# A change to a kernel

A Trainium2 kernel in Tile. Each change is traced through the code before it is run; then its result is given, and at the end why.

## The inputs

From the reference program:

~~~python
D_MODEL = 2048
BATCH = 1
SEQ = 256
DEPTH = 1
N_MIXERS = 3
N_MEM = 256
NORM_EPS = 1e-6
SSD_EXPAND = 2
SSD_INNER = SSD_EXPAND * D_MODEL
SSD_HEADDIM = 64
SSD_HEADS = SSD_INNER // SSD_HEADDIM
SSD_STATE = 128
SSD_GROUPS = 8
SSD_CONV = 4
SSD_CHUNK = 128
SSD_CONV_DIM = SSD_INNER + 2 * SSD_GROUPS * SSD_STATE
SSD_IN_DIM = SSD_INNER + SSD_CONV_DIM + 2 * SSD_HEADS
DT_MIN = 1e-3
DT_MAX = 1e-1
MLSTM_HEADS = 8
MLSTM_QK_DIM = D_MODEL // 2
MLSTM_V_DIM = D_MODEL
MLSTM_QK_HEAD = MLSTM_QK_DIM // MLSTM_HEADS
MLSTM_V_HEAD = MLSTM_V_DIM // MLSTM_HEADS
MLSTM_CHUNK = 128
MLSTM_IN_DIM = 2 * MLSTM_QK_DIM + 2 * MLSTM_V_DIM + 4 * MLSTM_HEADS
RG_WIDTH = D_MODEL
RG_BLOCKS = 8
RG_BLOCK_DIM = RG_WIDTH // RG_BLOCKS
RG_CONV = 4
RG_C = 8.0
RG_A_MIN = 0.9
RG_A_MAX = 0.999
XA_HEADS = 4
XA_HEAD_DIM = D_MODEL // XA_HEADS
FFN_DIM = 5632
FFN_CONV = 3
kernel_name = "bidir_hybrid_ssd_mlstm_rglru_trunk"
~~~

The reference program's inputs, by name, type and shape:

~~~text
x: float32 [1, 256, 2048]
mem: float32 [1, 256, 2048]
mem_norm: float32 [2048]
mix_norm: float32 [1, 2048]
xattn_norm: float32 [1, 2048]
xattn_wq: float32 [1, 2048, 2048]
xattn_wkv: float32 [1, 2048, 4096]
xattn_wo: float32 [1, 2048, 2048]
ffn_norm: float32 [1, 2048]
ffn_w_up: float32 [1, 2048, 11264]
ffn_conv_w: float32 [1, 3, 5632]
ffn_conv_b: float32 [1, 5632]
ffn_w_down: float32 [1, 5632, 2048]
ssd_w_in: float32 [1, 2048, 10368]
ssd_conv_w: float32 [1, 4, 6144]
ssd_conv_b: float32 [1, 6144]
ssd_dt_bias: float32 [1, 2, 64]
ssd_a_log: float32 [1, 2, 64]
ssd_d_skip: float32 [1, 64]
ssd_norm: float32 [1, 4096]
ssd_w_out: float32 [1, 4096, 2048]
mlstm_w_in: float32 [0, 2048, 6176]
mlstm_gate_bias: float32 [0, 4, 8]
mlstm_head_norm: float32 [0, 2048]
mlstm_w_out: float32 [0, 2048, 2048]
rglru_w_in: float32 [0, 2048, 4096]
rglru_conv_w: float32 [0, 4, 2048]
rglru_conv_b: float32 [0, 2048]
rglru_gate_w: float32 [0, 2, 8, 256, 512]
rglru_gate_b: float32 [0, 2, 8, 512]
rglru_lambda: float32 [0, 2, 2048]
rglru_w_out: float32 [0, 2048, 2048]
final_norm: float32 [2048]
~~~

## The kernel

This version passes the check below.

~~~python
from contextlib import ExitStack
import concourse.bass as bass
import concourse.tile as tile
from concourse import mybir
from concourse.masks import make_identity
from concourse._compat import with_exitstack
F32 = mybir.dt.float32
F32R = mybir.dt.float32r
AF = mybir.ActivationFunctionType
ALU = mybir.AluOpType
AX = mybir.AxisListType
P = 128
T = 256
D = 2048
INNER = 4096
GROUPS = 8
FFN = 5632
EPS = 1e-6
HEAD_SCALE = 512.0 ** -0.5
PARAM_WIDTHS = [
    ("g_mix", 16), ("g_xa", 16), ("g_ffn", 16), ("g_mem", 16), ("g_ssd", 32), ("dskip", 32),
    ("conv_w", 192), ("conv_b", 48), ("fconv_w", 132), ("fconv_b", 44), ("dt_bias", 1), ("a_log", 1),
]
PARAM_AT = {}
_at = 0
for _n, _w in PARAM_WIDTHS:
    PARAM_AT[_n] = _at
    _at += _w
NPARAM = _at
@with_exitstack
def kernel_body(
    ctx: ExitStack,
    tc: tile.TileContext,
    x: bass.AP,
    mem: bass.AP,
    params: bass.AP,
    final_norm: bass.AP,
    w_in: bass.AP,
    w_out: bass.AP,
    wq: bass.AP,
    wkv: bass.AP,
    wo: bass.AP,
    w_up: bass.AP,
    w_down: bass.AP,
    out: bass.AP,
):
    nc = tc.nc
    const = ctx.enter_context(tc.tile_pool(name="const", bufs=1))
    dram = ctx.enter_context(tc.tile_pool(name="dram", bufs=1, space=bass.MemoryType.DRAM))
    ring_raw = ctx.enter_context(tc.tile_pool(name="ring_raw", bufs=5))
    ring = ctx.enter_context(tc.tile_pool(name="ring", bufs=4))
    unit_pool = ctx.enter_context(tc.tile_pool(name="unit_pool", bufs=11))
    ps_g = ctx.enter_context(tc.tile_pool(name="ps_g", bufs=2, space=bass.MemoryType.PSUM))
    ps_m = ctx.enter_context(tc.tile_pool(name="ps_m", bufs=4, space=bass.MemoryType.PSUM))
    def sb(pool, shape, tag, dtype=F32, **kw):
        return pool.tile(shape, dtype, tag=tag, name=tag, **kw)
    def psum_g():
        return sb(ps_g, [P, 2, 512], "psg")
    def psum_m():
        return sb(ps_m, [P, 512], "psm")
    par = sb(const, [P, NPARAM], "par")
    nc.gpsimd.dma_start(out=par, in_=params)
    def pcol(name, i=0):
        c = PARAM_AT[name] + i
        return par[:, c:c + 1]
    ident = sb(const, [P, P], "ident")
    make_identity(nc, ident)
    ones = sb(const, [P, P], "ones")
    nc.gpsimd.memset(ones, 1.0)
    tri = sb(const, [P, 2, P], "tri")
    nc.gpsimd.memset(tri, 1.0)
    nc.gpsimd.affine_select(out=tri[:, 0, :], in_=tri[:, 0, :], compare_op=ALU.is_ge, fill=0.0,
                            base=0, pattern=[[1, P]], channel_multiplier=-1)
    nc.gpsimd.affine_select(out=tri[:, 1, :], in_=tri[:, 1, :], compare_op=ALU.is_ge, fill=0.0,
                            base=0, pattern=[[-1, P]], channel_multiplier=1)
    def new_unit():
        both = sb(unit_pool, [P, 4, 2, T], "unit", F32R)
        return both[:, :, 0, :], both[:, :, 1, :], both
    def split_scaled(unit, j, src, gcol):
        hi, lo, _ = unit
        nc.scalar.activation(out=hi[:, j, :], in_=src, func=AF.Identity, scale=gcol)
        nc.vector.scalar_tensor_tensor(out=lo[:, j, :], in0=src, scalar=gcol,
                                       in1=hi[:, j, :].bitcast(F32), op0=ALU.mult, op1=ALU.subtract)
    def split_plain(hi, lo, src):
        nc.scalar.copy(out=hi, in_=src)
        nc.vector.tensor_tensor(out=lo, in0=src, in1=hi.bitcast(F32), op=ALU.subtract)
    def load_raw(wv, k0, cols):
        width = sum(n for _, n in cols)
        kc = 1024 // width
        raw = sb(ring_raw, [P, kc, width], "raw")
        at = 0
        for c0, n in cols:
            nc.sync.dma_start(out=raw[:, :, at:at + n], in_=wv[:, k0:k0 + kc, c0:c0 + n])
            at += n
        return raw
    def load_weights(wv, k0, cols, raw=None):
        width = sum(n for _, n in cols)
        kc = 1024 // width
        if raw is None:
            raw = load_raw(wv, k0, cols)
        hi = sb(ring, [P, kc, width], "w_hi", F32R)
        lo = sb(ring, [P, kc, width], "w_lo", F32R)
        split_plain(hi, lo, raw)
        return hi, lo
    def kview(w):
        return w.rearrange("(kt p) n -> p kt n", p=P)
    def gemm_feat(units, wv, cols, k_first=0, first_raw=None):
        width = sum(n for _, n in cols)
        nft = width // P
        kc = 1024 // width
        nk = 4 * len(units)
        ps = psum_g()
        banks = [ps[:, b, :] for b in range((nft + 1) // 2)]
        for k0 in range(0, nk, kc):
            hi, lo = load_weights(wv, k_first + k0, cols, first_raw if k0 == 0 else None)
            for kk in range(kc):
                kt = k0 + kk
                uh = units[kt // 4][0][:, kt % 4, :]
                ul = units[kt // 4][1][:, kt % 4, :]
                for ft in range(nft):
                    dst = banks[ft // 2][:, (ft % 2) * T:(ft % 2 + 1) * T]
                    wh = hi[:, kk, ft * P:(ft + 1) * P]
                    wl = lo[:, kk, ft * P:(ft + 1) * P]
                    first = kt == 0 and ft % 2 == 0
                    last = kt == nk - 1 and (ft % 2 == 1 or ft == nft - 1)
                    nc.tensor.matmul(dst, wh, uh, start=first, stop=False, skip_group_check=True)
                    nc.tensor.matmul(dst, wh, ul, start=False, stop=False, skip_group_check=True)
                    nc.tensor.matmul(dst, wl, uh, start=False, stop=last, skip_group_check=True)
        return banks
    def gemm_feat_wide(units, wv, c0, dst):
        nk = 4 * len(units)
        ps = psum_g()
        for k0 in range(0, nk, 4):
            hi, lo = load_weights(wv, k0, [(c0, 2 * P)])
            for kk in range(4):
                kt = k0 + kk
                unit = units[kt // 4]
                for ft in range(2):
                    fs = slice(ft * P, (ft + 1) * P)
                    nc.tensor.matmul(ps[:, ft, :], hi[:, kk, fs], unit[2][:, kt % 4].rearrange("p s t -> p (s t)"),
                                     start=(kt == 0), stop=False, skip_group_check=True)
                    nc.tensor.matmul(ps[:, ft, :T], lo[:, kk, fs], unit[0][:, kt % 4, :], start=False,
                                     stop=(kt == nk - 1), skip_group_check=True)
        nc.scalar.copy(out=dst, in_=ps[:, :, T:])
        nc.vector.tensor_tensor(out=dst, in0=ps[:, :, :T], in1=dst, op=ALU.add)
    def gemm_tok(units, wv, c0, k_first=0):
        nk = 4 * len(units)
        banks = [psum_m() for _ in range(2)]
        for k0 in range(0, nk, 2):
            hi, lo = load_weights(wv, k_first + k0, [(c0, 512)])
            order = [(0, 0), (0, 1), (1, 0), (1, 1)]
            if k0 == nk - 2:
                order = [(0, 0), (1, 0), (0, 1), (1, 1)]
            for kk, tt in order:
                kt = k0 + kk
                uh = units[kt // 4][0][:, kt % 4, tt * P:(tt + 1) * P]
                ul = units[kt // 4][1][:, kt % 4, tt * P:(tt + 1) * P]
                nc.tensor.matmul(banks[tt], uh, hi[:, kk, :], start=(kt == 0), stop=False)
                nc.tensor.matmul(banks[tt], uh, lo[:, kk, :], start=False, stop=False)
                nc.tensor.matmul(banks[tt], ul, hi[:, kk, :], start=False, stop=(kt == nk - 1))
        return banks
    def two(bank):
        return bank.rearrange("p (j t) -> p j t", t=T)
    def rows2(r):
        return r.unsqueeze(1).broadcast_to([P, 2, T])
    def add_square(pool, acc, src2, first):
        if first:
            nc.scalar.activation(out=acc, in_=src2, func=AF.Square)
        else:
            sq = sb(pool, [P, 2, T], "sq")
            nc.scalar.activation(out=sq, in_=src2, func=AF.Square)
            nc.vector.tensor_tensor(out=acc, in0=acc, in1=sq, op=ALU.add)
    def rsqrt_mean(pool, dst, total, n, tags=("rs_v", "rs_s")):
        shape = [dst.shape[0], dst.shape[1]]
        v = sb(pool, shape, tags[0])
        s = sb(pool, shape, tags[1])
        nc.vector.tensor_scalar(out=v, in0=total, scalar1=1.0 / n, scalar2=EPS, op0=ALU.mult, op1=ALU.add)
        nc.scalar.activation(out=s, in_=v, func=AF.Sqrt)
        nc.vector.reciprocal(out=dst, in_=s)
        nc.vector.tensor_tensor(out=v, in0=v, in1=dst, op=ALU.mult)
        nc.vector.tensor_tensor(out=v, in0=v, in1=s, op=ALU.add)
        nc.vector.tensor_scalar(out=v, in0=v, scalar1=0.5, scalar2=None, op0=ALU.mult)
        nc.vector.reciprocal(out=dst, in_=v)
    def inv_rms(pool, acc, dst, n, tags=("rs_v", "rs_s")):
        ps = psum_m()
        nc.tensor.matmul(ps[:, :T], ones, acc[:, 0, :], start=True, stop=False)
        nc.tensor.matmul(ps[:, :T], ones, acc[:, 1, :], start=False, stop=True)
        rsqrt_mean(pool, dst, ps[:, :T], n, tags)
    r_mix = sb(const, [P, T], "r_mix")
    r_ssd = sb(const, [P, T], "r_ssd")
    xT_d = sb(dram, [P, 16, T], "xT_d")
    cum_d = sb(dram, [2, P, P], "cum_d")
    ecum_d = sb(dram, [P, P], "ecum_d")
    w_in_v = kview(w_in)
    units_mix = [new_unit() for _ in range(4)]
    with tc.tile_pool(name="xin", bufs=1) as xin:
        xt = [sb(xin, [P, D], f"x{tt}") for tt in range(2)]
        dt_w = []
        for q4 in range(4):
            if q4 == 2:
                dt_w.append(load_raw(w_in_v, 0, [(10240, P)]))
            for tt in range(2):
                nc.sync.dma_start(out=xt[tt][:, q4 * 512:(q4 + 1) * 512],
                                    in_=x[tt * P:(tt + 1) * P, q4 * 512:(q4 + 1) * 512])
        ss = sb(xin, [P, 2, 4], "x_ss")
        for u in range(4):
            stage = sb(xin, [P, 4, T], "x_stage", bufs=2)
            for jj in range(2):
                ps = psum_m()
                for j in range(2):
                    kt = u * 4 + jj * 2 + j
                    for tt in range(2):
                        nc.tensor.transpose(out=ps[:, j * T + tt * P:j * T + (tt + 1) * P],
                                            in_=xt[tt][:, kt * P:(kt + 1) * P], identity=ident)
                for j in range(2):
                    split_scaled(units_mix[u], jj * 2 + j, two(ps)[:, j, :], pcol("g_mix", u * 4 + jj * 2 + j))
                nc.vector.tensor_copy(out=stage[:, jj * 2:jj * 2 + 2, :], in_=two(ps))
            nc.sync.dma_start(out=xT_d[:, u * 4:(u + 1) * 4, :], in_=stage)
        dt_bank = gemm_feat(units_mix, w_in_v, [(10240, P)], first_raw=dt_w[0])[0]
        for q4 in range(4):
            for tt in range(2):
                junk = sb(xin, [P, 512], "x_junk")
                nc.scalar.activation(out=junk, in_=xt[tt][:, q4 * 512:(q4 + 1) * 512], func=AF.Square,
                                     accum_out=ss[:, tt, q4:q4 + 1])
        tot = sb(xin, [P, 2], "x_tot")
        r_x = sb(xin, [P, 2], "r_x")
        nc.vector.tensor_reduce(out=tot, in_=ss, axis=AX.X, op=ALU.add)
        rsqrt_mean(xin, r_x, tot, D)
        ps = psum_m()
        for tt in range(2):
            rb = sb(xin, [P, P], "r_b", bufs=2)
            nc.vector.tensor_scalar(out=rb, in0=ones, scalar1=r_x[:, tt:tt + 1], scalar2=None, op0=ALU.mult)
            nc.tensor.matmul(ps[:, tt * P:(tt + 1) * P], rb, ident, start=(tt == 0), stop=(tt == 1), skip_group_check=True)
        nc.vector.tensor_copy(out=r_mix, in_=ps[:, :T])
    dt_tok = sb(const, [P, 2, P], "dt_tok")
    ncum_tok = sb(const, [P, 2, P], "ncum_tok")
    dx_tok = sb(const, [P, 2, 64], "dx_tok")
    units_y = []
    with tc.tile_pool(name="ssd", bufs=1) as ssd:
        acc_y = sb(ssd, [P, 2, T], "acc_y")
        room = [sb(ssd, [P, 8, T], "r"), sb(ssd, [P, 4, T], "t2", bufs=2)]
        pieces = [room[0][:, i, :] for i in range(8)] + [room[1][:, i, :] for i in range(4)]
        xr = pieces[0]
        nc.vector.tensor_tensor(out=xr, in0=dt_bank[:, :T], in1=r_mix, op=ALU.mult)
        nc.vector.tensor_scalar(out=xr, in0=xr, scalar1=pcol("dt_bias"), scalar2=None, op0=ALU.add)
        ex = pieces[1]
        nc.scalar.activation(out=ex, in_=xr, func=AF.Abs)
        nc.scalar.activation(out=ex, in_=ex, func=AF.Exp, scale=-1.0)
        w1 = pieces[2]
        nc.vector.tensor_scalar(out=w1, in0=ex, scalar1=1.0, scalar2=None, op0=ALU.add)
        lw = pieces[3]
        nc.scalar.activation(out=lw, in_=w1, func=AF.Ln)
        nc.vector.tensor_scalar(out=w1, in0=w1, scalar1=-1.0, scalar2=None, op0=ALU.add)
        eq = pieces[4]
        nc.vector.tensor_scalar(out=eq, in0=w1, scalar1=0.0, scalar2=None, op0=ALU.is_equal)
        nc.vector.tensor_tensor(out=w1, in0=w1, in1=eq, op=ALU.add)
        nc.vector.reciprocal(out=w1, in_=w1)
        nc.vector.tensor_tensor(out=lw, in0=lw, in1=w1, op=ALU.mult)
        nc.vector.tensor_tensor(out=lw, in0=lw, in1=eq, op=ALU.add)
        nc.vector.tensor_tensor(out=lw, in0=lw, in1=ex, op=ALU.mult)
        dtT = pieces[5]
        nc.vector.scalar_tensor_tensor(out=dtT, in0=xr, scalar=0.0, in1=lw, op0=ALU.max, op1=ALU.add)
        a_neg = sb(const, [P, 1], "a_neg")
        nc.scalar.activation(out=a_neg, in_=pcol("a_log"), func=AF.Exp)
        nc.vector.tensor_scalar(out=a_neg, in0=a_neg, scalar1=-1.0, scalar2=None, op0=ALU.mult)
        laT = pieces[6]
        nc.vector.tensor_scalar(out=laT, in0=dtT, scalar1=a_neg, scalar2=None, op0=ALU.mult)
        la_tok = pieces[7].rearrange("p (c l) -> p c l", l=P)
        for src, dst in ((dtT, dt_tok), (laT, la_tok)):
            ps = psum_m()
            for c in range(2):
                nc.tensor.transpose(out=ps[:, c * P:(c + 1) * P], in_=src[:, c * P:(c + 1) * P], identity=ident)
            nc.vector.tensor_copy(out=dst.rearrange("p c h -> p (c h)"), in_=ps[:, :T])
        cumT = pieces[8].rearrange("p (c l) -> p c l", l=P)
        for c in range(2):
            ps = psum_m()
            nc.tensor.matmul(ps[:, :T], la_tok[:, c, :], tri.rearrange("p d l -> p (d l)"), start=True, stop=True)
            nc.vector.tensor_copy(out=cumT[0:64, c, :], in_=ps[0:64, 0:P])
            nc.vector.tensor_copy(out=cumT[64:128, c, :], in_=ps[64:128, P:2 * P])
            nc.sync.dma_start(out=cum_d[c], in_=cumT[:, c, :])
        dec = pieces[9][:, :P]
        for c, end in ((0, P - 1), (1, 0)):
            rows = slice(c * 64, (c + 1) * 64)
            nc.vector.tensor_scalar(out=dec[rows], in0=cumT[rows, c, :], scalar1=cumT[rows, c, end:end + 1],
                                    scalar2=None, op0=ALU.subtract)
            nc.scalar.activation(out=dec[rows], in_=dec[rows], func=AF.Exp, scale=-1.0)
            nc.vector.tensor_tensor(out=dec[rows], in0=dec[rows], in1=dtT[rows, c * P:(c + 1) * P], op=ALU.mult)
        ps = psum_m()
        for c in range(2):
            nc.tensor.transpose(out=ps[:, c * P:(c + 1) * P], in_=cumT[:, c, :], identity=ident)
        nc.vector.tensor_scalar(out=ncum_tok.rearrange("p c h -> p (c h)"), in0=ps[:, :T], scalar1=-1.0,
                                scalar2=None, op0=ALU.mult)
        ecum = pieces[10][:, :P]
        for c in range(2):
            rows = slice((1 - c) * 64, (2 - c) * 64)
            nc.scalar.activation(out=ecum[rows], in_=cumT[rows, c, :], func=AF.Exp)
        nc.sync.dma_start(out=ecum_d, in_=ecum)
        ps = psum_m()
        nc.tensor.transpose(out=ps[:, :P], in_=dec, identity=ident)
        nc.vector.tensor_copy(out=dx_tok.rearrange("p c h -> p (c h)"), in_=ps[:, :P])
        def conv_silu(banks, f0s, dst):
            for b, bank in enumerate(banks):
                s = sb(ssd, [P, 2, T], "cv_s", bufs=2)
                nc.vector.tensor_tensor(out=s, in0=two(bank), in1=rows2(r_mix), op=ALU.mult)
                a = dst[:, 2 * b:2 * b + 2, :]
                for j in range(2):
                    f = f0s[2 * b + j]
                    w = lambda t: pcol("conv_w", f * 4 + t)
                    nc.scalar.activation(out=a[:, j, :], in_=s[:, j, :], func=AF.Identity, scale=w(2), bias=pcol("conv_b", f))
                    for tap, off in ((0, 2), (1, 1)):
                        nc.vector.scalar_tensor_tensor(out=a[:, j, off:], in0=s[:, j, :T - off], scalar=w(tap),
                                                       in1=a[:, j, off:], op0=ALU.mult, op1=ALU.add)
                    nc.vector.scalar_tensor_tensor(out=a[:, j, :T - 1], in0=s[:, j, 1:], scalar=w(3),
                                                   in1=a[:, j, :T - 1], op0=ALU.mult, op1=ALU.add)
                nc.scalar.activation(out=a, in_=a, func=AF.Silu)
        def project(g):
            xs = sb(ssd, [P, 4, T], "xs", bufs=2)
            conv_silu(gemm_feat(units_mix, w_in_v, [(INNER + g * 512, 512)]), [g * 4 + j for j in range(4)], xs)
            bc = sb(ssd, [P, 2, T], "bc", bufs=2)
            conv_silu(gemm_feat(units_mix, w_in_v, [(2 * INNER + g * P, P), (2 * INNER + 1024 + g * P, P)]),
                      [32 + g, 40 + g], bc)
            return xs, bc
        def project_z(g):
            sz = sb(ssd, [P, 4, T], "sz")
            for b, bank in enumerate(gemm_feat(units_mix, w_in_v, [(g * 512, 512)])):
                nc.vector.tensor_tensor(out=sz[:, 2 * b:2 * b + 2, :], in0=two(bank), in1=rows2(r_mix), op=ALU.mult)
                nc.scalar.activation(out=sz[:, 2 * b:2 * b + 2, :], in_=sz[:, 2 * b:2 * b + 2, :], func=AF.Silu)
            return sz
        ecum_v = ecum_d.rearrange("(d g j q) l -> g q d j l", d=2, g=GROUPS, q=2)
        cum_v = cum_d.rearrange("c (d g h) l -> c g d h l", d=2, g=GROUPS)
        def scan_group(g, xs, bc, sz):
            hs = slice(g * 8, (g + 1) * 8)
            er = sb(ssd, [P, 2, 4, P], "er")
            for q in range(2):
                for d in range(2):
                    nc.sync.dma_start(out=er[q * 64:(q + 1) * 64, d], in_=ecum_v[g, q, d].partition_broadcast(64))
            xs_tok = sb(ssd, [P, 2, 512], "xs_tok")
            xsd = sb(ssd, [P, 2, 512], "xsd")
            for c in range(2):
                ps = psum_m()
                for j in range(4):
                    nc.tensor.transpose(out=ps[:, j * P:(j + 1) * P], in_=xs[:, j, c * P:(c + 1) * P], identity=ident)
                nc.scalar.copy(out=xs_tok[:, c, :], in_=ps)
                nc.vector.tensor_tensor(out=xsd[:, c, :].rearrange("p (h f) -> p h f", f=64),
                                        in0=ps.rearrange("p (h f) -> p h f", f=64),
                                        in1=dx_tok[:, c, hs].unsqueeze(2).broadcast_to([P, 8, 64]), op=ALU.mult)
            b_tok = sb(ssd, [P, 2, P], "b_tok")
            ps = psum_m()
            for c in range(2):
                nc.tensor.transpose(out=ps[:, c * P:(c + 1) * P], in_=bc[:, 0, c * P:(c + 1) * P], identity=ident)
            nc.scalar.copy(out=b_tok.rearrange("p c n -> p (c n)"), in_=ps[:, :T])
            st = sb(ssd, [P, 2, 512], "st")
            for c in range(2):
                ps = psum_m()
                nc.tensor.matmul(ps, b_tok[:, c, :], xsd[:, c, :], start=True, stop=True)
                nc.scalar.copy(out=st[:, c, :], in_=ps)
            for c in range(2):
                cl = slice(c * P, (c + 1) * P)
                r = sb(ssd, [P, 2, 8, P], "r")
                nc.sync.dma_start(out=r, in_=cum_v[c, g].partition_broadcast(P))
                ps_cb = psum_m()
                nc.tensor.matmul(ps_cb[:, :P], bc[:, 0, cl], bc[:, 1, cl], start=True, stop=True)
                cb = sb(ssd, [P, 2, P], "cb")
                nc.vector.tensor_tensor(out=cb, in0=ps_cb[:, :P].unsqueeze(1).broadcast_to([P, 2, P]), in1=tri, op=ALU.mult)
                t1 = r[:, 0]
                t2 = sb(ssd, [P, 8, P], "t2", bufs=2)
                for h in range(8):
                    hf, hb = g * 8 + h, 64 + g * 8 + h
                    nc.scalar.activation(out=t1[:, h, :], in_=t1[:, h, :], func=AF.Identity, bias=ncum_tok[:, c, hf:hf + 1])
                    nc.vector.scalar_tensor_tensor(out=t1[:, h, :], in0=r[:, 1, h, :], scalar=ncum_tok[:, c, hb:hb + 1],
                                                   in1=t1[:, h, :], op0=ALU.add, op1=ALU.min)
                nc.scalar.activation(out=t1, in_=t1, func=AF.Exp)
                for h in range(8):
                    hf, hb = g * 8 + h, 64 + g * 8 + h
                    nc.scalar.activation(out=t2[:, h, :], in_=cb[:, 1, :], func=AF.Copy, scale=dt_tok[:, c, hb:hb + 1])
                    nc.vector.scalar_tensor_tensor(out=t2[:, h, :], in0=cb[:, 0, :], scalar=dt_tok[:, c, hf:hf + 1],
                                                   in1=t2[:, h, :], op0=ALU.mult, op1=ALU.add)
                nc.vector.tensor_tensor(out=t2, in0=t2, in1=t1, op=ALU.mult)
                ps_o = psum_m()
                for j in range(4):
                    nc.tensor.matmul(ps_o[:, j * P:(j + 1) * P], st[:, 1 - c, j * P:(j + 1) * P], bc[:, 1, cl],
                                     start=(j == 0), stop=(j == 3), skip_group_check=True)
                ps_y = psum_m()
                for h in range(8):
                    dst = ps_y[(h % 2) * 64:(h % 2 + 1) * 64, (h // 2) * P:(h // 2 + 1) * P]
                    nc.tensor.matmul(dst, xs_tok[:, c, h * 64:(h + 1) * 64], t2[:, h, :],
                                     start=(h < 2), stop=(h >= 6), skip_group_check=True)
                for j in range(4):
                    nc.vector.scalar_tensor_tensor(out=xs[:, j, cl], in0=xs[:, j, cl], scalar=pcol("dskip", g * 4 + j),
                                                   in1=ps_y[:, j * P:(j + 1) * P], op0=ALU.mult, op1=ALU.add)
                yo = er[:, 1 - c]
                nc.vector.tensor_tensor(out=yo, in0=ps_o.rearrange("p (j l) -> p j l", l=P), in1=yo, op=ALU.mult)
                nc.vector.tensor_tensor(out=xs[:, :, cl], in0=xs[:, :, cl], in1=yo, op=ALU.add)
            unit = new_unit()
            for b in range(2):
                bs = slice(2 * b, 2 * b + 2)
                nc.vector.tensor_tensor(out=xs[:, bs, :], in0=xs[:, bs, :], in1=sz[:, bs, :], op=ALU.mult)
                add_square(ssd, acc_y, xs[:, bs, :], g == 0 and b == 0)
                for j in range(2 * b, 2 * b + 2):
                    split_scaled(unit, j, xs[:, j, :], pcol("g_ssd", g * 4 + j))
            units_y.append(unit)
        nxt = project(0)
        for g in range(GROUPS):
            cur = nxt
            if g + 1 < GROUPS:
                nxt = project(g + 1)
            sz = project_z(g)
            scan_group(g, *cur, sz)
        inv_rms(ssd, acc_y, r_ssd, INNER, ("cb", "b_tok"))
    def residual_units(pool, hT, banks, u, gname, acc_t, r=None):
        unit = new_unit()
        for b, bank in enumerate(banks):
            hv = hT[:, u * 4 + 2 * b:u * 4 + 2 * b + 2, :]
            if r is None:
                nc.vector.tensor_tensor(out=hv, in0=two(bank), in1=hv, op=ALU.add)
            else:
                t = sb(pool, [P, 2, T], "res_t", bufs=2)
                nc.vector.tensor_tensor(out=t, in0=two(bank), in1=rows2(r), op=ALU.mult)
                nc.vector.tensor_tensor(out=hv, in0=t, in1=hv, op=ALU.add)
            add_square(pool, acc_t, hv, u == 0 and b == 0)
            for j in range(2 * b, 2 * b + 2):
                split_scaled(unit, j, hT[:, u * 4 + j, :], pcol(gname, u * 4 + j))
        return unit
    units_mem = [new_unit() for _ in range(4)]
    with tc.tile_pool(name="memp", bufs=1) as memp:
        mt = []
        for tt in range(2):
            m = sb(memp, [P, D], f"mem{tt}")
            nc.sync.dma_start(out=m, in_=mem[tt * P:(tt + 1) * P, :])
            ss = sb(memp, [P, 4], f"mss{tt}")
            for q4 in range(4):
                junk = sb(memp, [P, 512], "junk")
                nc.scalar.activation(out=junk, in_=m[:, q4 * 512:(q4 + 1) * 512], func=AF.Square,
                                     accum_out=ss[:, q4:q4 + 1])
            rs = sb(memp, [P, 1], f"mrs{tt}")
            tot = sb(memp, [P, 1], f"mtot{tt}")
            nc.vector.tensor_reduce(out=tot, in_=ss, axis=AX.X, op=ALU.add)
            rsqrt_mean(memp, rs, tot, D)
            nc.vector.tensor_scalar(out=m, in0=m, scalar1=rs, scalar2=None, op0=ALU.mult)
            mt.append(m)
        for u in range(4):
            for jj in range(2):
                ps = psum_m()
                for j in range(2):
                    kt = u * 4 + jj * 2 + j
                    for tt in range(2):
                        nc.tensor.transpose(out=ps[:, j * T + tt * P:j * T + (tt + 1) * P],
                                            in_=mt[tt][:, kt * P:(kt + 1) * P], identity=ident)
                for j in range(2):
                    split_scaled(units_mem[u], jj * 2 + j, two(ps)[:, j, :], pcol("g_mem", u * 4 + jj * 2 + j))
    with tc.tile_pool(name="res", bufs=1) as res:
        hT = sb(res, [P, 16, T], "hT")
        r_xa = sb(res, [P, T], "r_xa")
        r_ffn = sb(res, [P, T], "r_ffn")
        nc.sync.dma_start(out=hT, in_=xT_d)
        with tc.tile_pool(name="att", bufs=1) as att:
            w_out_v = kview(w_out)
            units_xa = []
            acc_h = sb(att, [P, 2, T], "acc_h")
            for u in range(4):
                banks = gemm_feat(units_y, w_out_v, [(u * 512, 512)])
                units_xa.append(residual_units(att, hT, banks, u, "g_xa", acc_h, r_ssd))
            inv_rms(att, acc_h, r_xa, D)
            wkv_v = kview(wkv)
            wq_v = kview(wq)
            units_o = []
            r_col = sb(att, [P, 2], "r_col")
            ps = psum_m()
            for tt in range(2):
                nc.tensor.transpose(out=ps[:, tt * P:(tt + 1) * P], in_=r_xa[:, tt * P:(tt + 1) * P], identity=ident)
            nc.vector.tensor_scalar(out=r_col.unsqueeze(2), in0=ps[:, :T].rearrange("p (c l) -> p c l", l=P)[:, :, 0:1],
                                    scalar1=HEAD_SCALE, scalar2=None, op0=ALU.mult)
            def pair(tag, shape):
                return (sb(att, shape, tag + "_hi", F32R), sb(att, shape, tag + "_lo", F32R))
            def split_banks(dst, banks):
                for b, bank in enumerate(banks):
                    split_plain(dst[0][:, 2 * b:2 * b + 2, :], dst[1][:, 2 * b:2 * b + 2, :], two(bank))
                return dst
            def query(hd):
                return split_banks(pair("q", [P, 4, T]), gemm_feat(units_xa, wq_v, [(hd * 512, 512)]))
            def key(hd):
                return split_banks(pair("k", [P, 4, T]), gemm_feat(units_mem, wkv_v, [(hd * 512, 512)]))
            def value(hd):
                v = pair("v", [P, 2, 512])
                for tt, bank in enumerate(gemm_tok(units_mem, wkv_v, D + hd * 512)):
                    split_plain(v[0][:, tt, :], v[1][:, tt, :], bank)
                return v
            def three(out_ap, lhsT, rhs, first, last):
                nc.tensor.matmul(out_ap, lhsT[0], rhs[0], start=first, stop=False, skip_group_check=True)
                nc.tensor.matmul(out_ap, lhsT[0], rhs[1], start=False, stop=False, skip_group_check=True)
                nc.tensor.matmul(out_ap, lhsT[1], rhs[0], start=False, stop=last, skip_group_check=True)
            def weights_of(hd, q, k):
                ps = psum_m()
                for tt in range(2):
                    for j in range(4):
                        three(two(ps)[:, tt, :], [a[:, j, tt * P:(tt + 1) * P] for a in q], [a[:, j, :] for a in k],
                              tt == 0 and j == 0, tt == 1 and j == 3)
                mx = sb(att, [P, 2], "mx")
                nc.vector.tensor_reduce(out=mx, in_=two(ps), axis=AX.X, op=ALU.max)
                nc.vector.scalar_tensor_tensor(out=mx, in0=mx, scalar=-1.0, in1=r_col, op0=ALU.mult, op1=ALU.mult)
                p_t = sb(att, [P, 2, T], "p_t")
                sm = sb(att, [P, 2], "sm")
                for tt in range(2):
                    nc.scalar.activation(out=p_t[:, tt, :], in_=two(ps)[:, tt, :], func=AF.Exp, scale=r_col[:, tt:tt + 1],
                                         bias=mx[:, tt:tt + 1], accum_out=sm[:, tt:tt + 1])
                nc.vector.reciprocal(out=sm, in_=sm)
                for tt in range(2):
                    nc.vector.tensor_scalar(out=p_t[:, tt, :], in0=p_t[:, tt, :], scalar1=sm[:, tt:tt + 1],
                                            scalar2=None, op0=ALU.mult)
                return p_t
            def attend(hd, p_t, v):
                ps = psum_m()
                for mm in range(2):
                    for tt in range(2):
                        nc.tensor.transpose(out=ps[:, mm * T + tt * P:mm * T + (tt + 1) * P],
                                            in_=p_t[:, tt, mm * P:(mm + 1) * P], identity=ident)
                pT = pair("pT", [P, 2, T])
                split_plain(pT[0], pT[1], two(ps))
                banks = []
                for b in range(2):
                    ps = psum_m()
                    for j in range(2):
                        c0 = (2 * b + j) * P
                        for mm in range(2):
                            three(two(ps)[:, j, :], [a[:, mm, c0:c0 + P] for a in v], [a[:, mm, :] for a in pT],
                                  j == 0 and mm == 0, j == 1 and mm == 1)
                    banks.append(ps)
                units_o.append(split_banks(new_unit(), banks))
            q, k, v = query(0), key(0), value(0)
            for hd in range(4):
                p_t = weights_of(hd, q, k)
                if hd < 3:
                    q = query(hd + 1)
                attend(hd, p_t, v)
                if hd < 3:
                    k, v = key(hd + 1), value(hd + 1)
            wo_v = kview(wo)
            units_ffn = []
            acc_f = sb(att, [P, 2, T], "acc_h")
            for u in range(4):
                banks = gemm_feat(units_o, wo_v, [(u * 512, 512)])
                units_ffn.append(residual_units(att, hT, banks, u, "g_ffn", acc_f))
            inv_rms(att, acc_f, r_ffn, D)
        with tc.tile_pool(name="ffn", bufs=1) as ffn:
            h_tok = sb(ffn, [P, 2, D], "h_tok")
            fn_bc = sb(ffn, [P, D], "fn_bc")
            nc.sync.dma_start(out=fn_bc, in_=final_norm.partition_broadcast(P))
            w_up_v = kview(w_up)
            w_down_v = kview(w_down)
            def ffn_unit(i):
                sg = sb(ffn, [P, 4, T], "sg")
                for b in range(2):
                    s = sb(ffn, [P, 2, T], "f_s", bufs=2)
                    gemm_feat_wide(units_ffn, w_up_v, i * 512 + b * 256, s)
                    nc.vector.tensor_tensor(out=s, in0=s, in1=rows2(r_ffn), op=ALU.mult)
                    a = sb(ffn, [P, 2, T], "f_a")
                    for j in range(2):
                        f = i * 4 + 2 * b + j
                        w = lambda t: pcol("fconv_w", f * 3 + t)
                        nc.scalar.activation(out=a[:, j, :], in_=s[:, j, :], func=AF.Identity, scale=w(1),
                                             bias=pcol("fconv_b", f))
                        nc.vector.scalar_tensor_tensor(out=a[:, j, 1:], in0=s[:, j, :T - 1], scalar=w(0),
                                                       in1=a[:, j, 1:], op0=ALU.mult, op1=ALU.add)
                        nc.vector.scalar_tensor_tensor(out=a[:, j, :T - 1], in0=s[:, j, 1:], scalar=w(2),
                                                       in1=a[:, j, :T - 1], op0=ALU.mult, op1=ALU.add)
                    nc.scalar.activation(out=sg[:, 2 * b:2 * b + 2, :], in_=a, func=AF.Silu)
                unit = new_unit()
                for b in range(2):
                    bs = slice(2 * b, 2 * b + 2)
                    s = sb(ffn, [P, 2, T], "f_s", bufs=2)
                    gemm_feat_wide(units_ffn, w_up_v, FFN + i * 512 + b * 256, s)
                    nc.vector.tensor_tensor(out=s, in0=s, in1=rows2(r_ffn), op=ALU.mult)
                    nc.vector.tensor_tensor(out=s, in0=s, in1=sg[:, bs, :], op=ALU.mult)
                    split_plain(unit[0][:, bs, :], unit[1][:, bs, :], s)
                return unit
            def to_tokens():
                for tt in range(2):
                    for q4 in range(4):
                        ps = psum_m()
                        for j in range(4):
                            nc.tensor.transpose(out=ps[:, j * P:(j + 1) * P],
                                                in_=hT[:, q4 * 4 + j, tt * P:(tt + 1) * P], identity=ident)
                        nc.scalar.copy(out=h_tok[:, tt, q4 * 512:(q4 + 1) * 512], in_=ps)
            units_h = []
            for i in range(6):
                units_h.append(ffn_unit(i))
                if i == 0:
                    to_tokens()
            for n in range(4):
                for tt, bank in enumerate(gemm_tok(units_h, w_down_v, n * 512)):
                    hv = h_tok[:, tt, n * 512:(n + 1) * 512]
                    nc.vector.tensor_tensor(out=hv, in0=bank, in1=hv, op=ALU.add)
            units_h = [ffn_unit(i) for i in range(6, 11)]
            fss = sb(ffn, [P, 2, 4], "fss")
            warm = sb(ffn, [P, 1], "warm")
            nc.vector.tensor_tensor(out=warm, in0=units_h[-1][1][:, 3, 0:1].bitcast(F32),
                                    in1=units_h[-1][1][:, 3, 0:1].bitcast(F32), op=ALU.mult)
            nc.scalar.activation(out=warm, in_=warm, func=AF.Sqrt)
            for n in range(4):
                ns = slice(n * 512, (n + 1) * 512)
                for tt, bank in enumerate(gemm_tok(units_h, w_down_v, n * 512, k_first=24)):
                    hv = h_tok[:, tt, ns]
                    nc.vector.tensor_tensor(out=hv, in0=bank, in1=hv, op=ALU.add)
                    junk = sb(ffn, [P, 512], "f_junk")
                    nc.scalar.activation(out=junk, in_=hv, func=AF.Square, accum_out=fss[:, tt, n:n + 1])
                    if n < 3:
                        nc.vector.tensor_tensor(out=hv, in0=hv, in1=fn_bc[:, ns], op=ALU.mult)
            for tt in range(2):
                frs = sb(ffn, [P, 1], f"frs{tt}")
                ftot = sb(ffn, [P, 1], f"ftot{tt}")
                nc.vector.tensor_reduce(out=ftot, in_=fss[:, tt, :], axis=AX.X, op=ALU.add)
                rsqrt_mean(ffn, frs, ftot, D, (f"rs_v{tt}", f"rs_s{tt}"))
                for n in range(4):
                    ns = slice(n * 512, (n + 1) * 512)
                    hv = h_tok[:, tt, ns]
                    if n == 3:
                        nc.vector.scalar_tensor_tensor(out=hv, in0=hv, scalar=frs, in1=fn_bc[:, ns],
                                                       op0=ALU.mult, op1=ALU.mult)
                    elif n == 1:
                        nc.scalar.activation(out=hv, in_=hv, func=AF.Copy, scale=frs)
                    else:
                        nc.vector.tensor_scalar(out=hv, in0=hv, scalar1=frs, scalar2=None, op0=ALU.mult)
                    nc.sync.dma_start(out=out[tt * P:(tt + 1) * P, ns], in_=hv)
def kernel(**inputs):
    import numpy as _np
    import concourse.bacc as _bacc
    import concourse.tile as _tile
    from concourse import mybir as _mybir
    from concourse.bass_utils import run_bass_kernel_spmd as _run
    def cols(a):
        return _np.asarray(a).reshape(-1, P).T
    def taps(a):
        a = _np.asarray(a)
        return a.reshape(a.shape[0], -1, P).transpose(2, 1, 0).reshape(P, -1)
    dskip = _np.broadcast_to(_np.asarray(inputs["ssd_d_skip"][0]).reshape(64, 1), (64, 64))
    params = _np.ascontiguousarray(_np.concatenate([
        cols(inputs["mix_norm"][0]), cols(inputs["xattn_norm"][0]), cols(inputs["ffn_norm"][0]),
        cols(inputs["mem_norm"]), cols(inputs["ssd_norm"][0]), cols(dskip),
        taps(inputs["ssd_conv_w"][0]), cols(inputs["ssd_conv_b"][0]),
        taps(inputs["ffn_conv_w"][0]), cols(inputs["ffn_conv_b"][0]),
        cols(inputs["ssd_dt_bias"][0]), cols(inputs["ssd_a_log"][0])], axis=1))
    feeds = [
        ("x", inputs["x"][0]), ("mem", inputs["mem"][0]), ("params", params),
        ("final_norm", inputs["final_norm"]), ("w_in", inputs["ssd_w_in"][0]), ("w_out", inputs["ssd_w_out"][0]),
        ("wq", inputs["xattn_wq"][0]), ("wkv", inputs["xattn_wkv"][0]), ("wo", inputs["xattn_wo"][0]),
        ("w_up", inputs["ffn_w_up"][0]), ("w_down", inputs["ffn_w_down"][0]),
    ]
    nc = _bacc.Bacc("TRN2", target_bir_lowering=False, num_devices=1)
    arrays, args = {}, []
    for name, a in feeds:
        a = _np.ascontiguousarray(a)
        arrays[f"in_{name}_dram"] = a
        args.append(nc.dram_tensor(f"in_{name}_dram", a.shape, _mybir.dt.from_np(a.dtype), kind="ExternalInput").ap())
    args.append(nc.dram_tensor("out_0_dram", (T, D), _mybir.dt.float32, kind="ExternalOutput").ap())
    with _tile.TileContext(nc, schedule_with_timeline_sim=True) as tc:
        kernel_body(tc, *args)
    r = _run(nc, [arrays], core_ids=[0])
    return r.results[0]["out_0_dram"].reshape(1, T, D)
~~~

## The check

Each version is built for the chip and then run in the instruction-level simulator with its race detector on. The run must end, and the outputs must be finite and agree with the reference within bounds. A version can fail by a data race, a semaphore race, a deadlock, NaN or inf, wrong values, a read of memory that it has not written, or a refusal by the build. The simulator fills memory that was never written with NaN and refuses most reads of bytes that still belong to an earlier tile. Tile gives a tile its slot at its first write; tiles of one tag take their slots in the order in which the code first writes them, while other ready work may be reordered; a deadlock over slots is found when the kernel is built.

## Change 1, to the kernel above

~~~diff
--- before.py
+++ after.py
@@ -181,14 +181,24 @@
         nc.vector.tensor_tensor(out=v, in0=v, in1=s, op=ALU.add)
         nc.vector.tensor_scalar(out=v, in0=v, scalar1=0.5, scalar2=None, op0=ALU.mult)
         nc.vector.reciprocal(out=dst, in_=v)
-    def inv_rms(pool, acc, dst, n, tags=("rs_v", "rs_s")):
+    def inv_rms_cols(pool, acc, dst, n):
         ps = psum_m()
-        nc.tensor.matmul(ps[:, :T], ones, acc[:, 0, :], start=True, stop=False)
-        nc.tensor.matmul(ps[:, :T], ones, acc[:, 1, :], start=False, stop=True)
-        rsqrt_mean(pool, dst, ps[:, :T], n, tags)
+        for tt in range(2):
+            for j in range(2):
+                nc.tensor.matmul(ps[:, 2 * tt:2 * tt + 2], acc[:, j, tt * P:(tt + 1) * P], ones[:, 0:2],
+                                 start=(tt == 0 and j == 0), stop=(tt == 1 and j == 1), skip_group_check=True)
+        tot = sb(pool, [P, 2, 1], "rc_tot")
+        nc.vector.tensor_copy(out=tot, in_=ps[:, :4].rearrange("p (c l) -> p c l", l=2)[:, :, 0:1])
+        rsqrt_mean(pool, dst, tot.rearrange("p c l -> p (c l)"), n, ("rc_v", "rc_s"))
+    def spread_rows(pool, dst, col):
+        ps = psum_m()
+        for tt in range(2):
+            rb = sb(pool, [P, P], "r_b", bufs=2)
+            nc.vector.tensor_scalar(out=rb, in0=ones, scalar1=col[:, tt:tt + 1], scalar2=None, op0=ALU.mult)
+            nc.tensor.matmul(ps[:, tt * P:(tt + 1) * P], rb, ident, start=(tt == 0), stop=(tt == 1), skip_group_check=True)
+        nc.vector.tensor_copy(out=dst, in_=ps[:, :T])
     r_mix = sb(const, [P, T], "r_mix")
-    r_ssd = sb(const, [P, T], "r_ssd")
-    xT_d = sb(dram, [P, 16, T], "xT_d")
+    r_ssd = sb(const, [P, 2], "r_ssd")
     cum_d = sb(dram, [2, P, P], "cum_d")
     ecum_d = sb(dram, [P, P], "ecum_d")
     w_in_v = kview(w_in)
@@ -204,7 +214,6 @@
                                     in_=x[tt * P:(tt + 1) * P, q4 * 512:(q4 + 1) * 512])
         ss = sb(xin, [P, 2, 4], "x_ss")
         for u in range(4):
-            stage = sb(xin, [P, 4, T], "x_stage", bufs=2)
             for jj in range(2):
                 ps = psum_m()
                 for j in range(2):
@@ -214,8 +223,6 @@
                                             in_=xt[tt][:, kt * P:(kt + 1) * P], identity=ident)
                 for j in range(2):
                     split_scaled(units_mix[u], jj * 2 + j, two(ps)[:, j, :], pcol("g_mix", u * 4 + jj * 2 + j))
-                nc.vector.tensor_copy(out=stage[:, jj * 2:jj * 2 + 2, :], in_=two(ps))
-            nc.sync.dma_start(out=xT_d[:, u * 4:(u + 1) * 4, :], in_=stage)
         dt_bank = gemm_feat(units_mix, w_in_v, [(10240, P)], first_raw=dt_w[0])[0]
         for q4 in range(4):
             for tt in range(2):
@@ -226,12 +233,7 @@
         r_x = sb(xin, [P, 2], "r_x")
         nc.vector.tensor_reduce(out=tot, in_=ss, axis=AX.X, op=ALU.add)
         rsqrt_mean(xin, r_x, tot, D)
-        ps = psum_m()
-        for tt in range(2):
-            rb = sb(xin, [P, P], "r_b", bufs=2)
-            nc.vector.tensor_scalar(out=rb, in0=ones, scalar1=r_x[:, tt:tt + 1], scalar2=None, op0=ALU.mult)
-            nc.tensor.matmul(ps[:, tt * P:(tt + 1) * P], rb, ident, start=(tt == 0), stop=(tt == 1), skip_group_check=True)
-        nc.vector.tensor_copy(out=r_mix, in_=ps[:, :T])
+        spread_rows(xin, r_mix, r_x)
     dt_tok = sb(const, [P, 2, P], "dt_tok")
     ncum_tok = sb(const, [P, 2, P], "ncum_tok")
     dx_tok = sb(const, [P, 2, 64], "dx_tok")
@@ -406,70 +408,74 @@
                 nxt = project(g + 1)
             sz = project_z(g)
             scan_group(g, *cur, sz)
-        inv_rms(ssd, acc_y, r_ssd, INNER, ("cb", "b_tok"))
-    def residual_units(pool, hT, banks, u, gname, acc_t, r=None):
+        inv_rms_cols(ssd, acc_y, r_ssd, INNER)
+    def transposed_unit(u, src, gname):
         unit = new_unit()
-        for b, bank in enumerate(banks):
-            hv = hT[:, u * 4 + 2 * b:u * 4 + 2 * b + 2, :]
-            if r is None:
-                nc.vector.tensor_tensor(out=hv, in0=two(bank), in1=hv, op=ALU.add)
-            else:
-                t = sb(pool, [P, 2, T], "res_t", bufs=2)
-                nc.vector.tensor_tensor(out=t, in0=two(bank), in1=rows2(r), op=ALU.mult)
-                nc.vector.tensor_tensor(out=hv, in0=t, in1=hv, op=ALU.add)
-            add_square(pool, acc_t, hv, u == 0 and b == 0)
-            for j in range(2 * b, 2 * b + 2):
-                split_scaled(unit, j, hT[:, u * 4 + j, :], pcol(gname, u * 4 + j))
+        for jj in range(2):
+            ps = psum_m()
+            for j in range(2):
+                kt = u * 4 + jj * 2 + j
+                for tt in range(2):
+                    nc.tensor.transpose(out=ps[:, j * T + tt * P:j * T + (tt + 1) * P],
+                                        in_=src(tt, kt), identity=ident)
+            for j in range(2):
+                split_scaled(unit, jj * 2 + j, two(ps)[:, j, :], pcol(gname, u * 4 + jj * 2 + j))
         return unit
-    units_mem = [new_unit() for _ in range(4)]
-    with tc.tile_pool(name="memp", bufs=1) as memp:
-        mt = []
+    def residual_units(pool, h_tok, units, wv, gname, ss, r=None):
+        out_units = []
+        for u in range(4):
+            for tt, bank in enumerate(gemm_tok(units, wv, u * 512)):
+                hv = h_tok[:, tt, u * 512:(u + 1) * 512]
+                if r is None:
+                    nc.vector.tensor_tensor(out=hv, in0=bank, in1=hv, op=ALU.add)
+                else:
+                    nc.vector.scalar_tensor_tensor(out=hv, in0=bank, scalar=r[:, tt:tt + 1], in1=hv,
+                                                   op0=ALU.mult, op1=ALU.add)
+                junk = sb(pool, [P, 512], "h_junk", bufs=2)
+                nc.scalar.activation(out=junk, in_=hv, func=AF.Square, accum_out=ss[:, tt, u:u + 1])
+            out_units.append(transposed_unit(u, lambda tt, kt: h_tok[:, tt, kt * P:(kt + 1) * P], gname))
+        return out_units
+    def rms_cols(pool, ss, dst, tag):
+        tot = sb(pool, [P, 2], tag)
+        nc.vector.tensor_reduce(out=tot, in_=ss, axis=AX.X, op=ALU.add)
+        rsqrt_mean(pool, dst, tot, D)
+    with tc.tile_pool(name="res", bufs=1) as res:
+        h_tok = sb(res, [P, 2, D], "h_tok")
+        r_ffn = sb(res, [P, T], "r_ffn")
         for tt in range(2):
-            m = sb(memp, [P, D], f"mem{tt}")
-            nc.sync.dma_start(out=m, in_=mem[tt * P:(tt + 1) * P, :])
-            ss = sb(memp, [P, 4], f"mss{tt}")
-            for q4 in range(4):
-                junk = sb(memp, [P, 512], "junk")
-                nc.scalar.activation(out=junk, in_=m[:, q4 * 512:(q4 + 1) * 512], func=AF.Square,
-                                     accum_out=ss[:, q4:q4 + 1])
-            rs = sb(memp, [P, 1], f"mrs{tt}")
-            tot = sb(memp, [P, 1], f"mtot{tt}")
-            nc.vector.tensor_reduce(out=tot, in_=ss, axis=AX.X, op=ALU.add)
-            rsqrt_mean(memp, rs, tot, D)
-            nc.vector.tensor_scalar(out=m, in0=m, scalar1=rs, scalar2=None, op0=ALU.mult)
-            mt.append(m)
-        for u in range(4):
-            for jj in range(2):
-                ps = psum_m()
-                for j in range(2):
-                    kt = u * 4 + jj * 2 + j
-                    for tt in range(2):
-                        nc.tensor.transpose(out=ps[:, j * T + tt * P:j * T + (tt + 1) * P],
-                                            in_=mt[tt][:, kt * P:(kt + 1) * P], identity=ident)
-                for j in range(2):
-                    split_scaled(units_mem[u], jj * 2 + j, two(ps)[:, j, :], pcol("g_mem", u * 4 + jj * 2 + j))
-    with tc.tile_pool(name="res", bufs=1) as res:
-        hT = sb(res, [P, 16, T], "hT")
-        r_xa = sb(res, [P, T], "r_xa")
-        r_ffn = sb(res, [P, T], "r_ffn")
-        nc.sync.dma_start(out=hT, in_=xT_d)
+            nc.sync.dma_start(out=h_tok[:, tt, :], in_=x[tt * P:(tt + 1) * P, :])
         with tc.tile_pool(name="att", bufs=1) as att:
-            w_out_v = kview(w_out)
-            units_xa = []
-            acc_h = sb(att, [P, 2, T], "acc_h")
+            h_ss = sb(att, [P, 2, 4], "h_ss")
+            units_xa = residual_units(att, h_tok, units_y, kview(w_out), "g_xa", h_ss, r_ssd)
+            r_col = sb(att, [P, 2], "r_col")
+            rms_cols(att, h_ss, r_col, "h_tot")
+            nc.vector.tensor_scalar(out=r_col, in0=r_col, scalar1=HEAD_SCALE, scalar2=None, op0=ALU.mult)
+            units_mem = []
+            mt = []
+            for tt in range(2):
+                halves = []
+                mss = sb(att, [P, 4], f"mss{tt}")
+                for hf in range(2):
+                    m = sb(att, [P, 1024], ("k_hi", "k_lo", "v_hi", "v_lo")[tt * 2 + hf])
+                    nc.sync.dma_start(out=m, in_=mem[tt * P:(tt + 1) * P, hf * 1024:(hf + 1) * 1024])
+                    for q4 in range(2):
+                        junk = sb(att, [P, 512], "h_junk", bufs=2)
+                        nc.scalar.activation(out=junk, in_=m[:, q4 * 512:(q4 + 1) * 512], func=AF.Square,
+                                             accum_out=mss[:, 2 * hf + q4:2 * hf + q4 + 1])
+                    halves.append(m)
+                rs = sb(att, [P, 1], f"mrs{tt}")
+                tot = sb(att, [P, 1], f"mtot{tt}")
+                nc.vector.tensor_reduce(out=tot, in_=mss, axis=AX.X, op=ALU.add)
+                rsqrt_mean(att, rs, tot, D, (f"mv{tt}", f"ms{tt}"))
+                for m in halves:
+                    nc.vector.tensor_scalar(out=m, in0=m, scalar1=rs, scalar2=None, op0=ALU.mult)
+                mt.append(halves)
             for u in range(4):
-                banks = gemm_feat(units_y, w_out_v, [(u * 512, 512)])
-                units_xa.append(residual_units(att, hT, banks, u, "g_xa", acc_h, r_ssd))
-            inv_rms(att, acc_h, r_xa, D)
+                units_mem.append(transposed_unit(
+                    u, lambda tt, kt: mt[tt][kt // 8][:, (kt % 8) * P:(kt % 8 + 1) * P], "g_mem"))
             wkv_v = kview(wkv)
             wq_v = kview(wq)
             units_o = []
-            r_col = sb(att, [P, 2], "r_col")
-            ps = psum_m()
-            for tt in range(2):
-                nc.tensor.transpose(out=ps[:, tt * P:(tt + 1) * P], in_=r_xa[:, tt * P:(tt + 1) * P], identity=ident)
-            nc.vector.tensor_scalar(out=r_col.unsqueeze(2), in0=ps[:, :T].rearrange("p (c l) -> p c l", l=P)[:, :, 0:1],
-                                    scalar1=HEAD_SCALE, scalar2=None, op0=ALU.mult)
             def pair(tag, shape):
                 return (sb(att, shape, tag + "_hi", F32R), sb(att, shape, tag + "_lo", F32R))
             def split_banks(dst, banks):
@@ -534,15 +540,12 @@
                 attend(hd, p_t, v)
                 if hd < 3:
                     k, v = key(hd + 1), value(hd + 1)
-            wo_v = kview(wo)
-            units_ffn = []
-            acc_f = sb(att, [P, 2, T], "acc_h")
-            for u in range(4):
-                banks = gemm_feat(units_o, wo_v, [(u * 512, 512)])
-                units_ffn.append(residual_units(att, hT, banks, u, "g_ffn", acc_f))
-            inv_rms(att, acc_f, r_ffn, D)
+            f_ss = sb(att, [P, 2, 4], "f_ss")
+            units_ffn = residual_units(att, h_tok, units_o, kview(wo), "g_ffn", f_ss)
+            r_f = sb(att, [P, 2], "r_f")
+            rms_cols(att, f_ss, r_f, "f_tot")
+            spread_rows(att, r_ffn, r_f)
         with tc.tile_pool(name="ffn", bufs=1) as ffn:
-            h_tok = sb(ffn, [P, 2, D], "h_tok")
             fn_bc = sb(ffn, [P, D], "fn_bc")
             nc.sync.dma_start(out=fn_bc, in_=final_norm.partition_broadcast(P))
             w_up_v = kview(w_up)
@@ -573,19 +576,9 @@
                     nc.vector.tensor_tensor(out=s, in0=s, in1=sg[:, bs, :], op=ALU.mult)
                     split_plain(unit[0][:, bs, :], unit[1][:, bs, :], s)
                 return unit
-            def to_tokens():
-                for tt in range(2):
-                    for q4 in range(4):
-                        ps = psum_m()
-                        for j in range(4):
-                            nc.tensor.transpose(out=ps[:, j * P:(j + 1) * P],
-                                                in_=hT[:, q4 * 4 + j, tt * P:(tt + 1) * P], identity=ident)
-                        nc.scalar.copy(out=h_tok[:, tt, q4 * 512:(q4 + 1) * 512], in_=ps)
             units_h = []
             for i in range(6):
                 units_h.append(ffn_unit(i))
-                if i == 0:
-                    to_tokens()
             for n in range(4):
                 for tt, bank in enumerate(gemm_tok(units_h, w_down_v, n * 512)):
                     hv = h_tok[:, tt, n * 512:(n + 1) * 512]
~~~

### Trace

1. Hunks in order.
 - `inv_rms` goes; `inv_rms_cols` (one `psm` bank, tags `rc_tot`, `rc_v`, `rc_s`) and `spread_rows` (one `psm` bank, tag `r_b`) come in.
 - `r_ssd` shrinks from [P, T] to [P, 2]; `xT_d` goes.
 - In `xin`, `x_stage` and its store go; `r_mix` is built by `spread_rows(xin, r_mix, r_x)`.
 - The ssd tail calls `inv_rms_cols(ssd, acc_y, r_ssd, INNER)`.
 - `residual_units` is rewritten on tokens with `gemm_tok`; `transposed_unit` and `rms_cols` are new; `h_tok` replaces `hT`, in `res`.
 - The memory norm moves into `att`, borrowing tags `k_hi`, `k_lo`, `v_hi`, `v_lo`.
 - `r_col` and `r_ffn` come from `rms_cols`; `to_tokens` and the ffn `h_tok` go.

2. `inv_rms_cols`, arithmetic. `acc_y[:, j, tt*P:(tt+1)*P]` is stationary, K = 128 features and M = 128 tokens; `ones[:, 0:2]` is moving, N = 2. The output is `ps[:, 2tt:2tt+2]`, tokens on partitions. Both j halves must be summed, and they are: tt=0 uses columns 0–1 for j=0,1; tt=1 uses columns 2–3.

3. Are the accumulate bits right with one start? The first matmul (tt=0, j=0) has `start`. The Trainium skill's PSUM page says such a matmul clears the bits of the whole 2 KiB bank over the quadrants it writes, then sets those of its own columns. (0,1) finds bits set on columns 0–1 and adds. (1,0) has no start, finds bits clear on columns 2–3 and overwrites. (1,1) adds. The columns are disjoint and all four quadrants are covered, so the sums are right.

4. The read back: `ps[:, :4]` as [P, 2, 2], slice `0:1`, gives columns 0 and 2, both written. It goes to `tot` [P, 2, 1], viewed as [P, 2]. `rsqrt_mean` takes its shape from `dst`, [P, 2], and its scratch tags are also [P, 2]. No unwritten PSUM column is read.

5. SBUF space in the ssd phase, in bytes, since it is tight. Const before: par 2184 padded to 2208, ident/ones/dx_tok 1536, tri/r_mix/r_ssd/dt_tok/ncum_tok 5120, a_neg 32, together 8896. ring_raw 20480, ring 32768, units 11 × 8192 = 90112. ssd: acc_y 2K, r 8K, t2 8K, cv_s 4K, xs 8K, bc 4K, sz 4K, er 4K, xs_tok 4K, xsd 4K, b_tok 1K, st 4K, cb 1K, sq 2K = 58K = 59392. Total 211648 of about 212,800. Now r_ssd loses 992 and three `rc_` tags add 96: 210752. It fits.

6. SBUF in `att`: base now 151264; `res` has 16384 + 1024 = 17408. `att`: h_junk 4K, k and v 16K, q 8K, p_t 2K, pT 4K, r_b 1K = 35840, plus about twenty small tiles at 32 bytes, 640. Total near 205150, under the limit. In `ffn`, one 16 KiB token tile now stands where two did. Space is closed.

7. Unit slots, 11. Order of first writes: mix 4 (0–3), y 8 (4–11), xa 4, mem 4, o 4, ffn 4. y[7] takes a slot of mix after `project_z(7)`, as before. xa[0..2] take the three other mix slots while all eight y are still being read. xa[3] is the twelfth live unit: could it wait on itself? Its first write is in `transposed_unit(3)`, after `gemm_tok` for u=3, which is the last reader of every y. Those matmuls do not depend on xa[3], so a slot frees. The mem units then use freed y slots, 8 live.

8. Onwards: o[0..2] make 11 live. o[3] is written in `attend(3)`; `query(3)` ran in the hd=2 trip and was the last reader of xa, so four slots are free. ffn[0..3] follow with o live: 8. The code for `units_h` is unchanged. No cycle among units.

9. PSUM slots, `psm` bufs 4. For u=0, `gemm_tok` holds two banks; each is read by one Vector op `hv = bank…` and freed. That op needs only `hv`, which DMA filled, and `r_ssd`. The transposes for u need all h columns of block u, both tt, already added; two more banks are used and freed by `split_scaled`. The last trip is the same, with xa[3] settled in step 7. Nothing in this chain waits on a later bank.

10. Residual values. `bank[tt]` is tokens by 512 features, `hv = h_tok[:, tt, u*512:(u+1)*512]` matches. `in0=bank`, `scalar=r[:, tt:tt+1]`, `in1=hv` computes bank·r + h; r is per token on partitions. Operands: one PSUM tensor, one SBUF tensor, one SBUF pointer scalar. The PSUM page allows one PSUM tensor input. `nk` = 32 for y, 16 for o; kc = 2 divides both.

11. Is `h_tok` initialised before that add? `nc.sync.dma_start(out=h_tok[:, tt, :], in_=x[...])` writes all 2048 columns for both tt. `x` is an input never written, so dropping `xT_d` loses no ordering.

12. The statistics: `accum_out=ss[:, tt, u:u+1]` fills all eight of [2, 4] before the reduction over X to [P, 2]. For `f_ss` the same loop applies. `mss` columns `2*hf + q4` give 0, 1, 2, 3. All are written.

13. Borrowed tags. `m` under `k_hi` is [P, 1024] float32, 4096 bytes; the later `k_hi` is [P, 4, T] F32R, 4096 bytes too; `v_hi` [P, 2, 512] likewise. Does `key(0)` overwrite live memory rows? The release of `m` waits on the transposes in `transposed_unit`, and `key(0)` reads units_mem made from them, so the order is forced. Each F32R matmul operand is still written by the split instructions into the pair tile, not taken from `m`.

14. Indices of the memory transposes: kt=0 gives half 0, column 0; kt=7 gives half 0, 896; kt=8 gives half 1, 0; kt=15 gives half 1, 896. The lambda is called inside the same trip, and its tt and kt are parameters. The square reads `m` before the in-place scale; Tile tracks that hazard.

15. `r_col`: inverse rms per token times `HEAD_SCALE`, shape [P, 2], as `weights_of` expects. `spread_rows`: `rb[k, m] = col[k]`, times identity gives `col[n]` on every row; the second matmul lands on cleared bits. `r_ffn` is [P, T] in `res`, outliving `att`.

16. Stale names: `hT`, `r_xa`, `inv_rms`, `units_mem` at the old place, `to_tokens` have no remaining use. The ffn phase adds onto `h_tok`, which now holds the residual stream directly; the adds follow the transposes by tracked dependency.

17. Forecast: no fault was found. The riskiest new access is the twelfth unit, xa[3], closed by `gemm_tok(units, wv, u * 512)` preceding `transposed_unit` in the u=3 trip; next is the single-start bank in `inv_rms_cols`, closed by `start=(tt == 0 and j == 0)`. A pass is expected.

Verdict before the run: it passes the check (chance of passing: 88 in 100).

### Result

The version passed the check.

## Why change 1 passed

A near version deadlocked:

~~~text
DeadlockException: Deadlock detected!
Tile unit_7016 (needed by I-7022, InstActivation from kernel.py::81) is waiting for a slot of tag 'unit' (without tag= or offset=, a tile's tag is its name) of pool 'unit_pool' (bufs=11); all of that tag's slots are held by unit_1544, unit_2361, unit_3180, unit_3999, unit_4818, unit_5637, unit_6456, unit_6874, unit_6959, unit_6978, unit_6997.
Tile psm_7362 (needed by I-7370, InstMatmult from kernel.py::158) is waiting for a slot of tag 'psm' (without tag= or offset=, a tile's tag is its name) of pool 'ps_m' (bufs=4); all of that tag's slots are held by psm_7017, psm_7026, psm_7344, psm_7353.
[cut]
~~~

From that version to this one:

~~~diff
--- before.py
+++ after.py
@@ -440,23 +440,4 @@
         nc.vector.tensor_reduce(out=tot, in_=ss, axis=AX.X, op=ALU.add)
         rsqrt_mean(pool, dst, tot, D)
-    units_mem = []
-    with tc.tile_pool(name="memp", bufs=1) as memp:
-        mt = []
-        for tt in range(2):
-            m = sb(memp, [P, D], f"mem{tt}")
-            nc.sync.dma_start(out=m, in_=mem[tt * P:(tt + 1) * P, :])
-            ss = sb(memp, [P, 4], f"mss{tt}")
-            for q4 in range(4):
-                junk = sb(memp, [P, 512], "junk")
-                nc.scalar.activation(out=junk, in_=m[:, q4 * 512:(q4 + 1) * 512], func=AF.Square,
-                                     accum_out=ss[:, q4:q4 + 1])
-            rs = sb(memp, [P, 1], f"mrs{tt}")
-            tot = sb(memp, [P, 1], f"mtot{tt}")
-            nc.vector.tensor_reduce(out=tot, in_=ss, axis=AX.X, op=ALU.add)
-            rsqrt_mean(memp, rs, tot, D)
-            nc.vector.tensor_scalar(out=m, in0=m, scalar1=rs, scalar2=None, op0=ALU.mult)
-            mt.append(m)
-        for u in range(4):
-            units_mem.append(transposed_unit(u, lambda tt, kt: mt[tt][:, kt * P:(kt + 1) * P], "g_mem"))
     with tc.tile_pool(name="res", bufs=1) as res:
         h_tok = sb(res, [P, 2, D], "h_tok")
@@ -470,4 +451,27 @@
             rms_cols(att, h_ss, r_col, "h_tot")
             nc.vector.tensor_scalar(out=r_col, in0=r_col, scalar1=HEAD_SCALE, scalar2=None, op0=ALU.mult)
+            units_mem = []
+            mt = []
+            for tt in range(2):
+                halves = []
+                mss = sb(att, [P, 4], f"mss{tt}")
+                for hf in range(2):
+                    m = sb(att, [P, 1024], ("k_hi", "k_lo", "v_hi", "v_lo")[tt * 2 + hf])
+                    nc.sync.dma_start(out=m, in_=mem[tt * P:(tt + 1) * P, hf * 1024:(hf + 1) * 1024])
+                    for q4 in range(2):
+                        junk = sb(att, [P, 512], "h_junk", bufs=2)
+                        nc.scalar.activation(out=junk, in_=m[:, q4 * 512:(q4 + 1) * 512], func=AF.Square,
+                                             accum_out=mss[:, 2 * hf + q4:2 * hf + q4 + 1])
+                    halves.append(m)
+                rs = sb(att, [P, 1], f"mrs{tt}")
+                tot = sb(att, [P, 1], f"mtot{tt}")
+                nc.vector.tensor_reduce(out=tot, in_=mss, axis=AX.X, op=ALU.add)
+                rsqrt_mean(att, rs, tot, D, (f"mv{tt}", f"ms{tt}"))
+                for m in halves:
+                    nc.vector.tensor_scalar(out=m, in0=m, scalar1=rs, scalar2=None, op0=ALU.mult)
+                mt.append(halves)
+            for u in range(4):
+                units_mem.append(transposed_unit(
+                    u, lambda tt, kt: mt[tt][kt // 8][:, (kt % 8) * P:(kt % 8 + 1) * P], "g_mem"))
             wkv_v = kview(wkv)
             wq_v = kview(wq)
~~~

The weakest place is the order of first writes to tag `unit` (11 slots). Eight y units stay live until the last `gemm_tok` over `w_out`, that of u=3, reads them. Now three xa units fill the pool, and the twelfth, xa[3], is first written in `transposed_unit(u, …)` for u=3, after `gemm_tok(units, wv, u * 512)` has read every y for the last time. So the slot it needs comes free without it.

The near version wrote `units_mem` before that loop. Counting ids, unit_1544 to unit_6874 are likely the eight y units, unit_6959, unit_6978 and unit_6997 are mem[0..2], and unit_7016 is mem[3], the twelfth. Its transposes hold psm_7017 and psm_7026. By the id spacing, psm_7344 and psm_7353 are likely the transposes of xa[0], queued behind mem[3]. psm_7362 is then a `gemm_tok` bank of u=1, so the y readers cannot finish. The rule, first writes in code order within a tag, comes from the stated check; the cycle is read from the message's two waits, its ids and the code.

The kernel before the change also wrote mem first. There `gemm_feat` used `psum_g`, and `split_scaled` read `hT`, so banks freed without an xa slot.

On a chip. No chip run of this version is shown, and a pass in the simulator leaves that open.

The trace in hindsight. Step 7 decided it: xa[3] is the twelfth live unit, and its first write follows the last reader of y; mem units come only afterwards, 8 live. Step 9 closed the PSUM half: each `gemm_tok` bank of the residual loop is freed by one Vector op, and each transpose bank by `split_scaled` into a unit that gets its slot. Recounted: 210752 bytes in ssd, 205152 in `att` against "near 205150", and 4 + 4 + 3 = 11 in step 8, which is an upper bound, since `query(3)`, the last reader of xa, comes before `attend(2)` writes o[2]. The pass settles the slot order, the borrowed `k_hi` to `v_lo` tags and the single-start bank in the simulator. The trace did not say why the memory block had to move below the xa loop; the near version shows that.

To carry over. When a residual stage moves to transposes whose splits read PSUM directly, count live tiles of the shared SBUF tag at each first write, and check that a tile waiting for a slot does not hold the PSUM banks needed by the matmuls that would free it.
